# A change to a kernel

A Trainium2 kernel in raw Bass. Each change is traced through the code before it is run; then its result is given, and at the end why.

## The inputs

From the reference program:

~~~python
D_MODEL = 1024
BATCH = 1
SEQ = 1024
DEPTH = 1
HEAD_DIM = 64
ATTN_HEADS = 8
ATTN_KV_HEADS = 2
ATTN_GROUP = ATTN_HEADS // ATTN_KV_HEADS
RET_HEADS = 8
ATTN_WIDTH = ATTN_HEADS * HEAD_DIM
KV_WIDTH = ATTN_KV_HEADS * HEAD_DIM
RET_WIDTH = RET_HEADS * HEAD_DIM
MIX_WIDTH = ATTN_WIDTH + RET_WIDTH
IN_PROJ = ATTN_WIDTH + 2 * KV_WIDTH + 4 * RET_WIDTH
WINDOW = 128
BLOCK = 128
RET_CHUNK = 128
ROPE_THETA = 10000.0
D_FF = -(-8 * D_MODEL // (3 * 256)) * 256
EPS = 1e-6
NEG_INF = -1e30
DIL_GROUPS = ((128, 1), (512, 4), (2048, 16))
N_GROUPS = 3
HEADS_PER_GROUP = 4
N_ATTN_HEADS = N_GROUPS * HEADS_PER_GROUP
ATTN_W = N_ATTN_HEADS * HEAD_DIM
ATTN_OUT_W = HEADS_PER_GROUP * HEAD_DIM
BLK = 128
SGU_CHUNK = 128
SGU_GROUPS = 4
SGU_W = 512
SGU_GROUP_W = SGU_W // SGU_GROUPS
N_BRANCH = 2
IN_W = 3 * ATTN_W + 2 * SGU_W + N_BRANCH * D_MODEL
MEM_LEN = 256
MEM_HEADS = 4
MEM_HEAD_DIM = 128
MEM_W = MEM_HEADS * MEM_HEAD_DIM
D_FF_2 = -(-8 * D_MODEL // (3 * 256)) * 256
def setup_inputs(seed=0):
    out = dict(first_inputs(seed))
    for name, value in second_inputs(seed + 1).items():
        if name != "x":
            out[name + "_2"] = value
    return out
def setup_inputs(seed=0):
    import zlib
    import numpy as np
    out = dict(_drawn_inputs(seed))
    spreads = {}
    factors = {'q_norm_w': 8.0,
     'k_norm_w': 8.0,
     'attn_sink': 8.0,
     'ret_norm_w': 6.138,
     'ffn_norm_w': 3.774,
     'g_mix_2': 6.577,
     'b_gate_2': 4.126,
     'g_sgu_2': 8.0,
     'g_cross_2': 8.0,
     'g_mem_2': 8.0,
     'g_ffn_2': 13.162}
    for name, (base, spread) in spreads.items():
        noise = np.random.default_rng([zlib.crc32(name.encode()), seed]).standard_normal(out[name].shape)
        drawn = base * np.exp(spread * noise) if base else spread * noise
        out[name] = __import__('jax').numpy.asarray(drawn.astype(out[name].dtype))
    for name, factor in factors.items():
        out[name] = (out[name] * factor).astype(out[name].dtype)
    return out
~~~

## The kernel

This version passes the check below. Parts that the changes do not touch are left out, as marked.

~~~python
from contextlib import ExitStack
import numpy as np
import concourse.bass as bass
from concourse import mybir
F32 = mybir.dt.float32
F32R = mybir.dt.float32r
ACT = mybir.ActivationFunctionType
ALU = mybir.AluOpType
AX = mybir.AxisListType
P = 128
S = 1024
D = 1024
KT = D // P
HALF = 512
NB = S // P
FF = 2816
FT = FF // P
# ... lines 18 to 24 left out
N_FFN = 2 * FT + KT * len(PARTS)
# ... lines 26 to 34 left out
U_FFN2 = U_CO + 4
WO2_AT = [U_WO2 + t for t in (0, 1, 2, 3, 5, 7, 9, 11)]
MEM_AT = [U_WO2 + t for t in (4, 6, 8, 10, 12, 15, 17, 18)]
CQ_AT = [U_WO2 + t for t in (13, 14, 16, 19)]
WS_MID = dict(zip(WO2_AT + MEM_AT + CQ_AT, WO2_UNITS + MEM_UNITS + list(range(U_CQ, U_CO))))
UNITS = U_FFN2 + 2 * N_FFN
FFN_AT = (U_FFN1, U_FFN2 + N_FFN)
QUARTERS = ("A11", "A21", "A22", "A12")
GROUPS = ("P1", "P2", "P6", "P5", "P7", "P3", "P4")
D_GROUPS = ("P1", "P6", "P7", "P4", "P2", "P5", "P3")
# ... lines 45 to 53 stand in the diff
        seq.append(("fast", 2 + n // 7, GROUPS[n % 7]))
    seq += [("down", i, name) for at, i, name in downs if at >= 7 * FAST]
    return seq + [("last", LAST, "")]
SEQ = ffn_order()
def ffn_tables():
    done, slot, place, freed, after = {}, {}, {}, [], []
    n = 0
    def split(key, at, until):
        slot[key], place[key] = len(freed), at
        free = [freed[slot[k]] for k in slot if place[k] == at and k != key]
        after.append(max(after[-1:] + free[-1:] + [0]))
        freed.append(until)
    for kind, b, name in SEQ:
        if kind == "plain":
# ... lines 68 to 70 left out
            for q in QUARTERS:
                split((kind, b, q), len(freed) % 4, done[kind, b, "m" if q in ("A11", "A21") else "u1"])
        elif kind == "fast":
# ... lines 74 to 76 left out
        elif kind == "down":
# ... lines 78 to 88 left out
DONE, SLOT, PLACE, AFTER, N_DONE = ffn_tables()
N_SLOT = len(SLOT)
SLOT_OF = {n: key for key, n in SLOT.items()}
PIECE_OF = [("plain" if b < 2 else "fast", b, q) for b in range(FT) for q in QUARTERS]
PIECE = {key: r for r, key in enumerate(PIECE_OF)}
N_PIECE = len(PIECE)
D_LOADS = ("A11", "A21", "A22", "again", "A12")
D_PLACE = {"A11": 0, "A21": 1, "A22": 2, "again": 1, "A12": 1, 0: 0, 1: 2, 2: 1, 3: 0}
D_COUNT = {}
for _i in range(LAST):
    for _q in D_LOADS:
        D_COUNT["down", _i, _q] = 3 * _i + {"A21": 1, "again": 2, "A12": 3}[_q] if D_PLACE[_q] == 1 else _i + 1
D_COUNT.update({("last", LAST, 0): LAST + 1, ("last", LAST, 1): LAST + 1, ("last", LAST, 2): 3 * LAST + 1, ("last", LAST, 3): LAST + 2})
D_TOTAL = (LAST + 2, 3 * LAST + 1, LAST + 1)
D_AFTER = {"A11": "S4", "A21": "P3", "A22": "P5", 0: "S4", 1: "P5", 2: "P3"}
def ffn_loads():
    def end(kind, b, q):
        if kind == "plain":
            return SLOT[kind, b, q]
        return SLOT[kind, b, {"A11": "P6", "A21": "P7", "A22": "P4", "A12": "P3"}[q]]
    loads = [(end(*PIECE_OF[r - 6]) if r >= 6 else -1, r, key) for r, key in enumerate(PIECE_OF)]
    for n, (kind, i, q) in enumerate(D_COUNT):
        if q == "again":
            at = SLOT["down", i, "P7"]
        elif q == "A12":
            at = SLOT["down", i, "P4"]
        elif q == 3:
            at = SLOT["last", LAST, 0]
        elif i == 0:
            at = 9.5
        else:
            at = SLOT["down", i - 1, {"S4": "P2"}.get(D_AFTER[q], D_AFTER[q])] + .6
# ... lines 121 to 123 left out
OPERAND = {"P1": "B11", "P2": "B21", "P3": "B22", "P4": "T4", "P5": "T1", "P6": "T2", "P7": "T3"}
PART = {"B11": 0, "B21": 1, "B22": 2, "T1": 3, "T2": 4, "T3": 5, "T4": 6}
LAST_PART = {(0, 0): ("T2", "B11"), (0, 1): ("T4", "T3"), (1, 0): ("B21", "T1"), (1, 1): (None, "B22")}
N_HID, N_KEPT, N_SUMS, N_ADDED = 7 * LAST + 4, 4 * LAST + 2, 4 * LAST, 28 * LAST + 16
# ... lines 128 to 138 left out
NKEEP = 136
# ... lines 140 to 189 left out
    def at(self, back=0):
        v = self.n - back
        return v if self.reg is None else self.reg * self.per + v
# ... lines 193 to 205 left out
def program(nc, xT, memT, ws, vec, cst, rope, bias, wsp, bsg, outT):
# ... lines 207 to 210 left out
    with ctx:
# ... lines 212 to 220 left out
        WH = sb(ctx, "WH", [P, 2, 1024], F32R)
        WL = sb(ctx, "WL", [P, 2, 1024], F32R)
        VEC = sb(ctx, "VEC", [P, NVEC])
        CST = sb(ctx, "CST", [P, NKEEP])
        sb(ctx, "as_the_weights", [P, 32])
        ACC = sb(ctx, "ACC", [P, 2, HALF])
        SQ = sb(ctx, "SQ", [P, 2, HALF])
# ... lines 228 to 253 left out
        with ExitStack() as st:
            H = sb(st, "H", [P, KT, S])
            TR = sb(st, "TR", [P, 4, 6, HALF], F32R)
            PL = sb(st, "PL", [P, 7, HALF], F32R)
            PH = sb(st, "PH", [P, 2, HALF], F32R)
            RAWX = sb(st, "RAWX", [P, 2, HALF])
        with ExitStack() as st:
            sb(st, "gap8", [P, KT, S])
            sb(st, "gap9", [P, 4, 6, HALF])
            PV = sb(st, "PV", [P, 7, HALF])
        with ExitStack() as st:
            sb(st, "gap5", [P, KT, S])
            SC = sb(st, "SC", [P, 4, 6, HALF])
            BXH = sb(st, "BXH", [P, 4, HALF], F32R)
            BXL = sb(st, "BXL", [P, 4, HALF], F32R)
# ... lines 269 to 301 left out
        PS = ctx.enter_context(nc.psum_tensor("PS", [P, 8, HALF], F32))
        SB, OB, MB = 4, 6, 7
        IDENT, ONES = CST[:, 0:P], CST[:, P:NKEEP]
        def v(col, n=1):
            return VEC[:, col:col + n]
        def half(h):
            return slice(h * HALF, (h + 1) * HALF)
# ... lines 309 to 334 left out
        prod, w_sum, w_high, w_high0, w_low = map(sem, ("prod", "w_sum", "w_high", "w_high0", "w_low"))
# ... lines 336 to 338 left out
        p1_copied, u2_copied, p5_copied, c11_made, c22_made, c12_made, d_sum, h_sums, kept = map(sem, (
            "p1_copied", "u2_copied", "p5_copied", "c11_made", "c22_made", "c12_made", "d_sum", "h_sums", "kept"))
        th_made, gate_mul, hid_made, hid_high, hid_low, h_added = map(sem, (
            "th_made", "gate_mul", "hid_made", "hid_high", "hid_low", "h_added"))
# ... lines 343 to 440 left out
        def by_residue(dst, h, g):
            d = (1, 4, 16)[g]
            return dst.rearrange("p (r j) -> p j r", r=d)[:, h * (HALF // d):(h + 1) * (HALF // d), :]
# ... lines 444 to 453 left out
        WHS = WH[:].rearrange("p j (q c) -> p (j q) c", q=2)
        WLS = WL[:].rearrange("p j (q c) -> p (j q) c", q=2)
        TH2, P1C, S1 = SQ, ACC[:, 0], ACC[:, 1]
        U2C = XX[:, 0:HALF]
        def raw(r):
            return RAW4[:, r % 6] if r % 6 < 4 else RAWX[:, r % 6 - 4]
        def raw_of(kind, b, q):
            if kind in ("down", "last"):
                at = D_PLACE[q] + 1
                return XX[:, HALF * at:HALF * (at + 1)]
            return raw(PIECE[kind, b, q])
        def raw_loaded(eng, f, kind, b, q):
            if kind in ("down", "last"):
                eng.wait_ge(raw_down[D_PLACE[q]], 16 * (D_TOTAL[D_PLACE[q]] * f + D_COUNT[kind, b, q]))
                return
            r = PIECE[kind, b, q]
            before = len(range(r % 6, N_PIECE, 6)) * f
            eng.wait_ge(raw_ring[r % 6], 16 * (before + r // 6 + 1))
        def weight(s):
            kind, b, name = SLOT_OF[s]
            if kind in ("plain", "last"):
                return raw_of(kind, b, name)
            if name == "P5":
                return S1 if kind == "fast" else raw_of(kind, b, "A22")
            if name == "P4" and kind == "down":
                return raw_of(kind, b, "again")
            return raw_of(kind, b, {"P1": "A11", "P6": "A11", "P2": "A12", "P7": "A21", "P4": "A22", "P3": "A12"}[name])
# ... lines 481 to 489 left out
        def fast_input(name, kt):
            if name == "P1":
# ... lines 492 to 496 left out
            if name == "P5":
                return XH[:, kt, half(1)], XL[:, kt, half(1)]
            n = {"P6": 0, "P7": 2, "P4": 4}[name]
# ... lines 500 to 505 left out
        OF_SUM = {"P5": "S1", "P6": "S2", "P7": "S3", "P3": "S4"}
        @block.sync
        def _(sp):
# ... lines 509 to 517 left out
            def raw_freed(f, kind, b, q):
                if kind == "fast" and q == "A11":
                    sp.wait_ge(w_sum, 4 * (FAST * f + b - 2) + SUM_AT["S4"])
                name = q if kind == "plain" else {"A11": "P6", "A21": "P7", "A22": "P4", "A12": "P3"}[q]
                sp.wait_ge(w_low, N_SLOT * f + SLOT[kind, b, name] + 1)
            def down_freed(f, b, q):
                if q in ("again", "A12"):
                    sp.wait_ge(w_low, N_SLOT * f + SLOT["down", b, "P7" if q == "again" else "P4"] + 1)
                elif q == 3:
                    sp.wait_ge(w_low, N_SLOT * f + SLOT["last", b, 0] + 1)
                elif b == 0:
                    sp.wait_ge(t_split, 16 * f + 16)
                elif D_AFTER[q] == "S4":
                    sp.wait_ge(d_sum, 4 * (LAST * f + b - 1) + SUM_AT["S4"])
                else:
                    sp.wait_ge(w_low, N_SLOT * f + SLOT["down", b - 1, D_AFTER[q]] + 1)
            def ffn(f, u0):
                for kind, b, q in LOADS:
                    if kind in ("down", "last"):
# ... lines 537 to 542 left out
                        else:
                            u += 4 * (q in ("A21", "A22", "again"))
                            c += P * (q in ("A12", "A22", "again"))
                            src, parts = ws[u:u + 4, :, c:c + P], 4
                        sp.dma_start(raw_of(kind, b, q).rearrange("p (u c) -> p u c", u=parts),
# ... lines 548 to 555 left out
                    u = FFN_AT[f] + sum(2 * m + KT for m in PARTS[:n]) + 2 * (b - 8 * n) + (q in ("A21", "A22"))
                    c = HALF * (q in ("A12", "A22"))
                    sp.dma_start(raw(r), ws[u][:, c:c + HALF]).then_inc(raw_ring[r % 6], 16)
# ... lines 559 to 576 left out
        def _(pool):
            def split_unit(i, j, wait_used):
# ... lines 579 to 581 left out
                for q in range(2):
                    c = slice(512 * q, 512 * q + 512)
                    pool.tensor_tensor(WH[:, j, c], WRAW[:, j, c], ONES[:, 0:1].to_broadcast((P, 512)), ALU.mult).then_inc(hi_split, 1)
# ... lines 585 to 610 left out
                for j in range(2):
                    split_unit(i, j, True)
            def low_part(f, s):
                at = PLACE[SLOT_OF[s]]
                pool.tensor_tensor(WLS[:, at], weight(s), WHS[:, at].bitcast(F32), ALU.subtract).then_inc(w_low, 1)
            def plain(f, b, u0):
                for q in QUARTERS:
                    s = SLOT["plain", b, q]
                    if s < 4:
                        unit_done(pool, u0 - 2 + s // 2)
# ... lines 621 to 629 stand in the diff
                raw_loaded(pool, f, "fast", b, "A21")
                raw_loaded(pool, f, "fast", b, "A22")
                pool.tensor_tensor(S1, raw_of("fast", b, "A21"), raw_of("fast", b, "A22"), ALU.add).then_inc(w_sum, 1)
            def third_sum(f, b):
                a11, a21 = raw_of("fast", b, "A11"), raw_of("fast", b, "A21")
                raw_loaded(pool, f, "fast", b, "A11")
                pool.wait_ge(w_sum, 4 * (FAST * f + b - 2) + SUM_AT["S1"])
                pool.tensor_tensor(a21, a11, a21, ALU.subtract).then_inc(w_sum, 1)
            def fast(f, b, name):
                at = FAST * f + b - 2
                a11, a12 = raw_of("fast", b, "A11"), raw_of("fast", b, "A12")
                s = SLOT["fast", b, name]
# ... lines 642 to 648 stand in the diff
                    pool.wait_ge(w_sum, 4 * at + SUM_AT["S3"])
                    pool.tensor_tensor(a11, S1, a11, ALU.subtract).then_inc(w_sum, 1)
                if name == "P2":
                    pool.wait_ge(w_low, N_SLOT * f + s + 1)
                    pool.wait_ge(w_sum, 4 * at + SUM_AT["S2"])
                    pool.tensor_tensor(a12, a12, a11, ALU.subtract).then_inc(w_sum, 1)
                if name == "P3" and b + 1 < FT:
# ... lines 656 to 675 stand in the diff
                if name == "P2":
                    pool.wait_ge(w_low, N_SLOT * f + s + 1)
# ... lines 678 to 684 stand in the diff
                        fast(f, b, name)
                    elif kind == "down":
                        down(f, b, name)
# ... lines 688 to 694 stand in the diff
                    pool.wait_ge(squared, base + n + 1)
                    pool.wait_ge(summed, base + n)
                    pool.tensor_tensor(ACC[:, 0], ACC[:, 0], SQ[:, n % 2], ALU.add).then_inc(summed, 1)
            ffn(0, U_FFN1)
            i = U_FFN1 // 2
            for j in range(2):
                pool.wait_ge(raw_in[j], 16 * i + 16)
                for q in range(2):
                    c = slice(512 * q, 512 * q + 512)
                    pool.wait_ge(prod, DONE["last", LAST, 9 + 4 * j + 2 * q])
                    pool.tensor_tensor(WH[:, j, c], WRAW[:, j, c], ONES[:, 0:1].to_broadcast((P, 512)), ALU.mult).then_inc(hi_split, 1)
# ... lines 706 to 712 left out
        def _(pe):
            nm = Count(m_full)
            def products(bank, j, kts, rh, rl, wcol=0, cols=HALF, hook=None, split=None):
                for n, kt in enumerate(kts):
# ... lines 717 to 759 left out
            def norm_sums(k, h):
                pe.wait_ge(summed, 2 * h + 2 if not k else 16 * k + 4 if h else 16 * k - 4 if k in (2, 5) else 16 * k + 3)
                for b in range(4 * h, 4 * h + 4):
                    last = pe.matmul(PS[:, MB, b:b + 1], ACC[:, b // 4, blk(b % 4)], ONES[:, 0:1], start=True, stop=True)
                last.then_inc(col_sum, 1)
            def norm_spread(k, h):
                pe.wait_ge(inv_root, 2 * k + h + 1)
                for b in range(4 * h, 4 * h + 4):
                    last = pe.matmul(PS[:, OB + h, blk(b % 4)], STAT[:, 8 + b:9 + b].to_broadcast((P, P)), IDENT,
# ... lines 769 to 823 left out
            def after1(g):
# ... lines 825 to 841 left out
                elif kind == "v":
# ... lines 843 to 897 left out
            for g in range(4, 44):
# ... lines 899 to 902 left out
                def hook(kt):
# ... lines 904 to 908 left out
                    elif done < g - 1 and kt in ((5, 7) if g == 4 else (2, 5) if s < 1 else (6,)):
# ... lines 910 to 946 left out
            def r_spreads(n):
# ... lines 948 to 951 left out
                elif n >= 4:
                    pe.wait_ge(r_copied, NB)
                for b in range(4):
                    for hh in range(2):
                        c = 8 * j + 2 * b + hh
                        last = pe.matmul(PS[64 * hh:64 * hh + 64, r_bank(n), blk(b)],
                                         r_stat(h)[:, c:c + 1].to_broadcast((P, 64)), IDENT, start=True, stop=True)
# ... lines 959 to 993 left out
            def ffn(f, u0, xs, k):
                split = N_SLOT * f
                BEGIN = "P1", "P5", "P2"
                def three(bank, at, c, xh, xl, start, stop, on=False):
                    w = slice(c, c + P)
                    pe.matmul(PS[:, bank], WHS[:, at, w], xh, start=start and not on, stop=False, skip_group_check=on)
                    pe.matmul(PS[:, bank], WHS[:, at, w], xl, start=False, stop=False, skip_group_check=on)
                    return pe.matmul(PS[:, bank], WLS[:, at, w], xh, start=False, stop=stop, skip_group_check=on)
                def plain(b):
# ... lines 1003 to 1010 left out
                    for h in range(2):
                        for kt in range(KT):
# ... lines 1013 to 1015 left out
                            for m in range(2):
                                s = SLOT["plain", b, QUARTERS[m] if kt < 4 else QUARTERS[3 - m]]
# ... lines 1018 to 1023 left out
                                pe.matmul(PS[:, bank], WHS[:, s % 4, w], xh, start=(kt == 0), stop=False)
# ... lines 1025 to 1027 left out
                                last = pe.matmul(PS[:, bank], WHS[:, s % 4, w], xl, start=False, stop=(kt == KT - 1))
                                if kt == KT - 1 or (h, kt, m) == (1, 3, 1):
                                    last.then_inc(prod, 1)
                def fast(b, name):
                    at = FAST * f + b - 2
                    bank = {"P2": 1, "P5": 2, "P3": 2}.get(name, chain_bank(b))
                    if name == "P1":
                        pe.wait_ge(hid_made, 44 * f + 2 * (b - 2) + 2)
# ... lines 1036 to 1039 left out
                    if name == "P5" and b > 2:
                        pe.wait_ge(c12_made, at)
                    if name == "P7":
# ... lines 1043 to 1045 left out
                    if name == "P4":
# ... lines 1047 to 1049 left out
                    for kt in range(4):
                        if b == 2 and name in ("P5", "P7", "P6", "P4"):
                            pe.wait_ge(t_split, 16 * f + 4 * kt + {"P5": 1, "P7": 2, "P6": 3, "P4": 4}[name])
                        xh, xl = fast_input(name, kt)
                        last = three(bank, PLACE[key], kt * P, xh, xl, kt == 0, kt == 3, name not in BEGIN)
                    last.then_inc(prod, 1)
                def down(i, name):
                    key = "down", i, name
                    low = part(OPERAND[name])
                    n = 7 * i + D_GROUPS.index(name)
                    pe.wait_ge(hid_low, N_HID * f + n + 1)
                    if n == 0:
                        pe.wait_ge(hid_made, 44 * f + 4)
                    pe.wait_ge(w_low, split + SLOT[key] + 1)
                    for t in range(4):
                        if n:
                            pe.wait_ge(h_added, N_ADDED * f + 4 * (n - 1) + t + 1)
                        three(4 + t, PLACE[key], t * P, PH[:, n % 2], low, True, True,
                              name not in BEGIN).then_inc(prod, 1)
                def last_outputs():
                    pe.wait_ge(hid_low, N_HID * (f + 1) - 1)
                    pe.wait_ge(hid_made, 44 * (f + 1))
                    for o in range(16):
                        t, h = down_tile(o)
                        key = "last", LAST, t // 2
# ... lines 1075 to 1081 left out
                        last.then_inc(prod, 1)
                        if o == 11:
                            norm_sums(k + 1, 0)
                for kind, b, name in SEQ:
                    if kind == "plain":
                        plain(b)
                    elif kind == "fast":
                        fast(b, name)
                    elif kind == "down":
                        down(b, name)
# ... lines 1092 to 1098 left out
            def scores2(s):
# ... lines 1100 to 1108 left out
                elif (s - 32) % 16 == 1:
# ... lines 1110 to 1122 left out
            def values2(s):
# ... lines 1124 to 1135 left out
                for n, c in ((1, 6), (2, 0)):
                    for hh in range(2):
                        r = slice(64 * hh, 64 * hh + 64)
                        last = pe.matmul(PS[r, OB, blk(n)], stat2(s, c + hh).to_broadcast((P, 64)), IDENT,
# ... lines 1140 to 1174 left out
            for k, (u, h) in enumerate(SLOTS):
# ... lines 1176 to 1232 left out
            for n in range(1, 4):
# ... lines 1234 to 1236 left out
                if n == 1:
                    pe.wait_ge(mem_sq, 1)
                    for b in range(2):
                        for kt in range(KT):
                            last = pe.matmul(PS[:, MB, b:b + 1], XX[:, kt * MEM + b * P:kt * MEM + (b + 1) * P], ONES[:, 0:1],
                                             start=(kt == 0), stop=(kt == KT - 1))
                    last.then_inc(mem_sum, 1)
                if n == 2:
                    pe.wait_ge(mem_inv, 1)
                    for b in range(2):
                        last = pe.matmul(PS[:, MB, blk(b)], STAT[:, 42 + b:43 + b].to_broadcast((P, P)), IDENT,
# ... lines 1248 to 1289 left out
            def turn3(c):
# ... lines 1291 to 1293 left out
                elif c == 1:
# ... lines 1295 to 1341 left out
        def _(act):
# ... lines 1343 to 1357 left out
            def norm_high(k, first=0, last=16):
                for n in range(first, last):
# ... lines 1360 to 1363 left out
                    high(XH[:, n % 8, half(n // 8)], XX[:, (n % 2) * HALF:(n % 2 + 1) * HALF])
# ... lines 1365 to 1378 left out
            act.dma_start(ONES, cst[:, C_ONE:C_ONE + NKEEP - P]).then_inc(vec_in, 16)
# ... lines 1380 to 1433 left out
            def after1(g):
# ... lines 1435 to 1447 left out
                elif kind == "v":
# ... lines 1449 to 1561 left out
                            act.activation(SQ[:, h], H[:, 2 * i + j, half(h)], ACT.Square).then_inc(squared, 1)
                            nsq.n += 1
                nsq.end(3)
                last_squares(u0, k)
            def vm_copy(n):
                act.wait_ge(vm_turned, n + 1)
                act.activation(VM[:, :, blk(n)], PS[:, 4, 0:2 * P].rearrange("p (a b) -> p a b", a=2),
                               ACT.Copy).then_inc(vm_copied, 1)
            def ffn(f, k):
                hid, bases = 44 * f, N_DONE * f
                sums, keeps = N_SUMS * f, N_KEPT * f
# ... lines 1573 to 1579 stand in the diff
                    elif kind == "fast":
                        act.wait_ge(w_sum, 4 * (FAST * f + b - 2) + SUM_AT[OF_SUM[name]])
                    else:
                        act.wait_ge(d_sum, 4 * (LAST * f + b) + SUM_AT[OF_SUM[name]])
                    act.activation(WHS[:, PLACE[SLOT_OF[s]]], weight(s), ACT.Copy).then_inc(w_high, 1)
                def high_parts(done):
                    for s in range(12, N_SLOT):
                        if AFTER[s] == done:
                            high_part(s)
                def tanh(b, h, src):
                    i = (b - 1) // 2
                    if b % 2:
                        act.wait_ge(kept, keeps + 4 * i + 1 + h)
                    elif b:
                        act.wait_ge(kept, keeps + 4 * i + 3 + h)
                        act.wait_ge(h_sums, sums + 4 * i + 4 - h)
                    act.activation(TH2[:, h], src, ACT.Tanh, scale=0.5).then_inc(th_made, 1)
                def keep(name, h):
                    act.activation(value(name), TH2[:, h], ACT.Copy).then_inc(kept, 1)
                def part_high(n):
                    i, name = n // 7, OPERAND[D_GROUPS[n % 7]]
                    if name in ("B21", "B22"):
                        act.wait_ge(kept, keeps + 4 * i + (3 if name == "B21" else 4))
                    else:
                        act.wait_ge(h_sums, sums + 4 * i + {"B11": 1, "T1": 4, "T3": 2, "T2": 4, "T4": 4}[name])
                    act.activation(PH[:, n % 2], value(name), ACT.Copy).then_inc(hid_high, 1)
                def last_high(n, h, src):
                    act.activation(last_part(n, h)[0], src, ACT.Copy).then_inc(hid_high, 1)
                def t_highs(kt):
                    base = 16 * f + 4 * kt
                    act.wait_ge(t_made, base + 1)
                    act.activation(XH[:, kt, half(1)], XX[:, 0:HALF], ACT.Copy).then_inc(t_high, 1)
                    act.wait_ge(t_made, base + 4)
                    for n, at in ((1, 2), (2, 0), (3, 4)):
                        act.activation(TR[:, kt, at], XX[:, HALF * n:HALF * (n + 1)], ACT.Copy).then_inc(t_high, 1)
                for n in range(16):
                    kt, h = n % 8, n // 8
                    if n == 2:
                        norm_root(k, 1)
                    act.wait_ge(scaled, nsc.n + 1)
                    nsc.n += 1
                    high(plain_input(kt, h)[0], scaled_input(kt, h))
# ... lines 1622 to 1644 stand in the diff
                    at, chain = FAST * f + b - 2, PS[:, chain_bank(b)]
                    act.wait_ge(prod, bases + DONE["fast", b, name])
                    if name == "P1":
                        if b > 2:
                            act.wait_ge(hid_made, hid + 2 * b - 1)
                        act.activation(P1C, chain, ACT.Copy).then_inc(p1_copied, 1)
# ... lines 1651 to 1657 stand in the diff
                    if name == "P6":
                        if b > 2:
                            act.wait_ge(gate_mul, hid + 2 * b)
                        act.activation(U2C, chain, ACT.Copy).then_inc(u2_copied, 1)
# ... lines 1662 to 1680 stand in the diff
                    if name == "P3" and i + 1 < LAST:
                        keep("B22", 1)
                    if n < 7 * LAST:
                        part_high(n)
# ... lines 1685 to 1690 stand in the diff
                        fast(b, name)
                    elif kind == "down":
                        down(b, name)
                    else:
                        for o in range(16):
                            act.wait_ge(h_added, N_ADDED * (f + 1) - 16 + o + 1)
                            act.wait_ge(summed, nsq.n - 1)
                            t, h = down_tile(o)
                            act.activation(SQ[:, nsq.n % 2], H[:, t, half(h)], ACT.Square).then_inc(squared, 1)
                            nsq.n += 1
# ... lines 1701 to 1713 left out
            def evacuate2(k):
# ... lines 1715 to 1731 left out
                elif kind in "su":
# ... lines 1733 to 1833 left out
            for n in range(16):
                if n == 8 or n % 8 == 7:
                    act.wait_ge(merged, 15 + n // 8)
                elif n < 8:
# ... lines 1838 to 1937 left out
        def _(dve):
# ... lines 1939 to 1946 left out
            def add_squares():
                h = nsm.n % 2
                dve.wait_ge(squared, nsm.at() + 1)
                dve.tensor_tensor(ACC[:, h], ACC[:, h], SQ[:, h], ALU.add).then_inc(summed, 1)
# ... lines 1951 to 1965 left out
            def norm_scale(k, gain):
                for n in range(17):
                    if n < 16:
# ... lines 1969 to 1975 left out
                        dve.scalar_tensor_tensor(out=XX[:, (n % 2) * HALF:(n % 2 + 1) * HALF], in0=H[:, kt, half(h)],
# ... lines 1977 to 1979 left out
                    if n:
# ... lines 1981 to 1983 left out
                        low(XL[:, m % 8, half(m // 8)], XX[:, (m % 2) * HALF:(m % 2 + 1) * HALF],
# ... lines 1985 to 1996 left out
            def x_sums(q):
                dve.wait_ge(squared, q + 1)
                sq, acc = x_squares(q), ACC[:, q // 2]
                link(dve.tensor_tensor(sq[:, 0:2], sq[:, 0:2], sq[:, 2:4], ALU.add))
                a = sq[:, 0]
                if q % 2:
                    dve.wait_ge(summed, q)
                    link(dve.tensor_tensor(acc, acc, a, ALU.add))
                    a = acc
                dve.tensor_tensor(acc, a, sq[:, 1], ALU.add).then_inc(summed, 1)
# ... lines 2007 to 2017 left out
            def rooted1(g):
# ... lines 2019 to 2024 left out
                elif KIND1[SLOTS1[g - 2][0]] == "v":
                    dve.wait_ge(m_full, MF[g - 2])
                elif KIND1[SLOTS1[g - 2][0]] == "g":
# ... lines 2028 to 2031 left out
            def finish1(g):
# ... lines 2033 to 2038 left out
                if kind == "g":
                    dve.wait_ge(gate_th, g - 2 * U_RG + 1)
                    dve.scalar_tensor_tensor(out=RG[:, u - U_RG, half(h)], in0=r, scalar=1.0, in1=a,
                                             op0=ALU.add, op1=ALU.mult).then_inc(gated, 1)
# ... lines 2043 to 2051 left out
                if kind == "q":
                    j = u - U_Q1
                    dve.tensor_tensor(Q1[:, j, half(h)], a, r, ALU.add).then_inc(proj_done, 1)
# ... lines 2055 to 2058 left out
                elif kind == "k":
                    dve.tensor_tensor(K1[:, half(h)], a, r, ALU.add).then_inc(proj_done, 1)
                else:
                    dst = RK[:, u - U_RK, half(h)] if kind == "r" else RQ[:, u - U_RQ, half(h)]
                    dve.tensor_tensor(dst, a, r, ALU.add).then_inc(proj_done, 1)
# ... lines 2064 to 2072 left out
            def soft1a(s):
# ... lines 2074 to 2086 left out
                for hh in range(2):
                    ins = dve.scalar_tensor_tensor(out=p[:, hh], in0=PS[:, SB + hh, 0:nk], scalar=query_norm(j, b, 2)[:, hh:hh + 1],
                                                   in1=XX[:, off:off + nk], op0=ALU.mult, op1=ALU.add)
# ... lines 2090 to 2096 left out
            def soft1b(s):
                nk = window(step1(s)[0])[1] * P
                dve.wait_ge(exped, s + 1)
                link(dve.tensor_tensor(stat(s, 6), stat(s, 6), stat(s, 8), ALU.add))
# ... lines 2101 to 2123 left out
            def r_fold(t):
# ... lines 2125 to 2140 left out
                dve.tensor_tensor(dst, TST[:], kv, ALU.add).then_inc(r_state, 1)
# ... lines 2142 to 2216 left out
            def add_result(t, h, bank, use):
                dve.wait_ge(full[bank], use + 1)
                x = H[:, t, half(h)]
                dve.tensor_tensor(x, x, PS[:, bank], ALU.add).then_inc(free[bank], 1)
            def residual(u0, k=None):
                sums = k is not None
                with dve.Fori(0, 3 if sums else 4) as i:
                    if sums:
                        nsm.loop(i, 4)
                    for j in range(2):
                        for h in range(2):
# ... lines 2228 to 2230 left out
                            dve.tensor_tensor(t, t, PS[:, bank], ALU.add).then_inc(free[bank], 1)
                            if sums:
                                dve.wait_ge(squared, nsm.at() + 1)
                                dve.tensor_tensor(ACC[:, h], ACC[:, h], SQ[:, h], ALU.add).then_inc(summed, 1)
# ... lines 2235 to 2244 left out
            def ffn(f, k, gain):
                hid, bases = 44 * f, N_DONE * f
# ... lines 2247 to 2263 left out
                def t_sums(kt):
                    base = 16 * f + 4 * kt
                    t1, t3, t2, t4 = (XX[:, HALF * n:HALF * (n + 1)] for n in range(4))
# ... lines 2267 to 2277 left out
                    for n, (t, at) in enumerate(((t3, 2), (t2, 0), (t4, 4))):
                        dve.wait_ge(t_high, base + n + 2)
                        dve.tensor_tensor(TR[:, kt, at + 1], t, TR[:, kt, at].bitcast(F32), ALU.subtract).then_inc(t_split, 1)
                def gate(b, h, x):
                    dve.wait_ge(th_made, hid + 2 * b + h + 1)
                    dve.scalar_tensor_tensor(out=TH2[:, h], in0=TH2[:, h], scalar=1.0, in1=x, op0=ALU.add,
                                             op1=ALU.mult).then_inc(gate_mul, 1)
                def hidden(b, h, x):
                    dve.wait_ge(gate_mul, hid + 2 * b + h + 1)
                    dve.scalar_tensor_tensor(out=TH2[:, h], in0=TH2[:, h], scalar=0.5, in1=x, op0=ALU.mult,
                                             op1=ALU.mult).then_inc(hid_made, 1)
                def part_low(n):
                    name = OPERAND[D_GROUPS[n % 7]]
                    dve.wait_ge(hid_high, highs + n + 1)
                    dve.tensor_tensor(part(name), value(name), PH[:, n % 2].bitcast(F32), ALU.subtract).then_inc(hid_low, 1)
                def last_low(n, h, src):
                    hi, lo = last_part(n, h)
                    dve.wait_ge(hid_high, highs + 7 * LAST + 2 * n + h + 1)
                    dve.tensor_tensor(lo, src, hi.bitcast(F32), ALU.subtract).then_inc(hid_low, 1)
                def first_sum(i):
                    dve.wait_ge(kept, keeps + 4 * i + 2)
                    dve.tensor_tensor(value("T1"), value("T3"), value("B11"), ALU.subtract).then_inc(h_sums, 1)
                def other_sums(i):
                    dve.wait_ge(hid_made, hid + 4 * i + 4)
                    dve.wait_ge(h_sums, sums + 4 * i + 1)
                    dve.tensor_tensor(value("T3"), TH2[:, 1], value("T3"), ALU.subtract).then_inc(h_sums, 1)
                    dve.tensor_tensor(value("T2"), TH2[:, 1], value("T1"), ALU.subtract).then_inc(h_sums, 1)
                    dve.wait_ge(h_sums, sums + 4 * i + 3)
                    dve.tensor_tensor(value("T4"), TH2[:, 0], value("T2"), ALU.subtract).then_inc(h_sums, 1)
                def plain_half(b, h):
                    gate(b, h, PS[:, 4 * b + h])
                    dve.wait_ge(prod, bases + DONE["plain", b, ("u0", "u1")[h]])
                    hidden(b, h, PS[:, 4 * b + 2 + h])
                plain_half(0, 0)
                t_sums(0)
# ... lines 2313 to 2332 stand in the diff
                        dve.tensor_tensor(P1C, P1C, chain, ALU.add).then_inc(c22_made, 1)
                    if name == "P3":
                        dve.wait_ge(prod, bases + DONE["fast", b, name])
                        dve.wait_ge(u2_copied, at + 1)
                        dve.tensor_tensor(U2C, U2C, PS[:, 2], ALU.add).then_inc(c12_made, 1)
                    if name == "P4":
                        gate(b, 1, U2C)
                        dve.wait_ge(c22_made, at + 1)
# ... lines 2341 to 2349 stand in the diff
                        dve.wait_ge(prod, bases + DONE["down", i, name, t])
                        outs = {"P2": (0, 0), "P1": (0, 0), "P6": (0, 1), "P7": (1, 1), "P4": (1, 0), "P5": (1, 1), "P3": (0, 1)}
                        up, h = outs[name]
                        x = H[:, 4 * up + t, half(h)]
                        dve.tensor_tensor(x, x, PS[:, 4 + t], ALU.add).then_inc(h_added, 1)
                    n = 7 * i + D_GROUPS.index(name) + 2
                    if name == "P5" and i + 1 < LAST:
                        first_sum(i + 1)
                    if n < 7 * LAST:
                        part_low(n)
# ... lines 2360 to 2365 stand in the diff
                    dve.wait_ge(w_low, N_SLOT * f + SLOT["fast", FT - 1, "P5"] + 1)
                    dve.wait_ge(hid_made, hid + 44)
                    clear_sums()
                    base = 16 * (k + 1) + 4 - 16
                    for o in range(17):
                        if o < 16:
                            t, h = down_tile(o)
                            dve.wait_ge(prod, bases + DONE["last", LAST, o])
                            dve.tensor_tensor(H[:, t, half(h)], H[:, t, half(h)], PS[:, o % 4], ALU.add).then_inc(h_added, 1)
                        if o >= 9:
# ... lines 2376 to 2379 left out
                            dve.tensor_tensor(ACC[:, 1], ACC[:, 1], SQ[:, (o - 1) % 2], ALU.add).then_inc(summed, 1)
                        if o == 13:
                            norm_inverse(k + 1, 0)
                for kind, b, name in SEQ[2:]:
                    if kind == "fast":
                        fast(b, name)
                    elif kind == "down":
                        down(b, name)
# ... lines 2388 to 2395 left out
            def soft2(s):
# ... lines 2397 to 2405 left out
                dve.tensor_tensor(p, PS[:, SB:SB + 2, 0:nk], BIAS[:, g % 2, 2 * j:2 * j + 2, 2 * P - nk:2 * P],
                                  ALU.add).then_inc(masked, 1)
# ... lines 2408 to 2410 left out
            def merge2(s):
# ... lines 2412 to 2435 left out
                dve.tensor_tensor(yz, yz, match(part), ALU.add).then_inc(o_out, 1)
                dve.wait_ge(o_out, s + 1)
            def gelu_a(k):
# ... lines 2439 to 2441 left out
                dve.scalar_tensor_tensor(out=SQ[:, h], in0=SQ[:, h], scalar=1.0, in1=PS[:, bank], op0=ALU.add,
                                         op1=ALU.mult).then_inc(gelu_arg, 1)
            def gelu_b(k):
# ... lines 2445 to 2452 left out
                dve.scalar_tensor_tensor(out=dst, in0=SQ[:, h], scalar=1.0, in1=PS[:, bank], op0=ALU.add,
# ... lines 2454 to 2461 left out
            def mix(n):
                gi, h = n // 2, n % 2
                dve.wait_ge(m_full, mb_before(49) + n + 1)
                dve.scalar_tensor_tensor(out=VS[:, 4 * h:4 * h + 4, blk(gi)],
                                         in0=PS[:, MB].rearrange("p (a b) -> p a b", a=4), scalar=v(V_GSGU + gi),
                                         in1=BSG[:, gi].unsqueeze(1).broadcast_to((P, 4, P)), op0=ALU.mult,
                                         op1=ALU.add).then_inc(mix_read, 1)
# ... lines 2469 to 2513 left out
            for i in range(8):
                u = U_GATE + 3 * i + 2
                j = u % 2
                for h in range(2):
# ... lines 2518 to 2522 left out
                    dve.scalar_tensor_tensor(out=t0, in0=t0, scalar=1.0, in1=PS[:, 2 * j + h], op0=ALU.add,
                                             op1=ALU.mult).then_inc(free[2 * j + h], 1)
                    dve.scalar_tensor_tensor(out=t1, in0=t1, scalar=1.0, in1=PS[:, 4 + h], op0=ALU.add,
                                             op1=ALU.mult).then_inc(free[4 + h], 1)
                    dve.wait_ge(free[4 + h], uses[u][4 + h] + 1)
                    dve.tensor_tensor(mg(i)[:, half(h)], t0, t1, ALU.add).then_inc(merged, 1)
# ... lines 2529 to 2602 left out
def ffn_units(gate, up, down):
    out, at = [], 0
    g, u = tiles(gate), tiles(up)
    for n in PARTS:
        out.append(np.stack([g[at:at + n], u[at:at + n]], 1).reshape(2 * n, P, 1024))
        out.append(pad(tiles(down[at * P:(at + n) * P])))
# ... lines 2609 to 2676 left out
~~~

## The check

Each version is built for the chip and then run in the instruction-level simulator with its race detector on. The run must end, and the outputs must be finite and agree with the reference within bounds. A version can fail by a data race, a semaphore race, a deadlock, NaN or inf, wrong values, a read of memory that it has not written, or a refusal by the build. The simulator fills memory that was never written with NaN and refuses most reads of bytes that still belong to an earlier tile.

## Change 1, to the kernel above

~~~diff
--- before.py
+++ after.py
@@ -45,9 +45,10 @@
 FAST = FT - 2
 DOWNS = FT // 2
 LAST = DOWNS - 1
-D_LAG = 3
 def ffn_order():
-    downs = [(14 * i + D_LAG + 2 * d, i, name) for i in range(LAST) for d, name in enumerate(D_GROUPS)]
+    def at(n):
+        return 7 * FAST if n >= 7 * LAST - 2 else 2 * n + max(3, 7 - n // 2)
+    downs = [(at(7 * i + d), i, name) for i in range(LAST) for d, name in enumerate(D_GROUPS)]
     seq = [("plain", 0, ""), ("plain", 1, "")]
     for n in range(7 * FAST):
         seq += [("down", i, name) for at, i, name in downs if at == n]
@@ -621,9 +622,12 @@
                     else:
                         pool.wait_ge(prod, N_DONE * f + AFTER[s])
                     raw_loaded(pool, f, "plain", b, q)
-                    pool.tensor_tensor(WHS[:, s % 4], weight(s), ONES[:, 0:1].to_broadcast((P, HALF)),
-                                       ALU.mult).then_inc(w_high0, 1)
-                    pool.wait_ge(w_high0, 8 * f + s + 1)
+                    if b == 0:
+                        pool.tensor_tensor(WHS[:, s % 4], weight(s), ONES[:, 0:1].to_broadcast((P, HALF)),
+                                           ALU.mult).then_inc(w_high0, 1)
+                        pool.wait_ge(w_high0, 4 * f + s + 1)
+                    else:
+                        pool.wait_ge(w_high, (N_SLOT - 4) * f + s - 3)
                     low_part(f, s)
             def first_sum(f, b):
                 pool.wait_ge(w_low, N_SLOT * f + (SLOT["fast", b - 1, "P5"] + 1 if b > 2 else 8))
@@ -642,7 +646,7 @@
                 if b == 2 and name == "P1":
                     first_sum(f, b)
                     third_sum(f, b)
-                pool.wait_ge(w_high, (N_SLOT - 8) * f + s - 7)
+                pool.wait_ge(w_high, (N_SLOT - 4) * f + s - 3)
                 low_part(f, s)
                 if name == "P1":
                     pool.wait_ge(w_low, N_SLOT * f + s + 1)
@@ -656,20 +660,20 @@
                     first_sum(f, b + 1)
                 if name == "P4" and b + 1 < FT:
                     third_sum(f, b + 1)
+            def down_first_sum(f, i):
+                raw_loaded(pool, f, "down", i, "A21")
+                raw_loaded(pool, f, "down", i, "A22")
+                a21, a22 = raw_of("down", i, "A21"), raw_of("down", i, "A22")
+                pool.tensor_tensor(a22, a21, a22, ALU.add).then_inc(d_sum, 1)
             def down(f, i, name):
                 at = LAST * f + i
                 a11, a21, a22, a12 = (raw_of("down", i, q) for q in QUARTERS)
                 s = SLOT["down", i, name]
+                pool.wait_ge(w_high, (N_SLOT - 4) * f + s - 3)
+                low_part(f, s)
                 if name == "P1":
-                    raw_loaded(pool, f, "down", i, "A21")
-                    raw_loaded(pool, f, "down", i, "A22")
-                    pool.tensor_tensor(a22, a21, a22, ALU.add).then_inc(d_sum, 1)
-                    raw_loaded(pool, f, "down", i, "A11")
                     pool.wait_ge(d_sum, 4 * at + SUM_AT["S1"])
                     pool.tensor_tensor(a21, a11, a21, ALU.subtract).then_inc(d_sum, 1)
-                pool.wait_ge(w_high, (N_SLOT - 8) * f + s - 7)
-                low_part(f, s)
-                if name == "P1":
                     pool.wait_ge(w_low, N_SLOT * f + s + 1)
                     pool.wait_ge(d_sum, 4 * at + SUM_AT["S3"])
                     pool.tensor_tensor(a11, a22, a11, ALU.subtract).then_inc(d_sum, 1)
@@ -678,7 +682,9 @@
                     pool.wait_ge(d_sum, 4 * at + SUM_AT["S2"])
                     pool.tensor_tensor(a12, a12, a11, ALU.subtract).then_inc(d_sum, 1)
             def ffn(f, u0):
-                for kind, b, name in SEQ:
+                for n, (kind, b, name) in enumerate(SEQ):
+                    if SEQ[n + 1:n + 2] and SEQ[n + 1][0] == "down" and SEQ[n + 1][2] == "P1":
+                        down_first_sum(f, SEQ[n + 1][1])
                     if kind == "plain":
                         plain(f, b, u0)
                     elif kind == "fast":
@@ -688,7 +694,7 @@
                     else:
                         for q in range(4):
                             s = SLOT["last", b, q]
-                            pool.wait_ge(w_high, (N_SLOT - 8) * f + s - 7)
+                            pool.wait_ge(w_high, (N_SLOT - 4) * f + s - 3)
                             low_part(f, s)
                 base = 16 * (2 + 3 * f) - 12
                 for n in range(8):
@@ -1573,7 +1579,7 @@
                 def high_part(s):
                     kind, b, name = SLOT_OF[s]
                     act.wait_ge(prod, bases + AFTER[s])
-                    if kind == "last":
+                    if kind in ("plain", "last"):
                         raw_loaded(act, f, kind, b, name)
                     elif name in ("P1", "P2", "P4"):
                         raw_loaded(act, f, kind, b, {"P1": "A11", "P2": "A12", "P4": "A22" if kind == "fast" else "again"}[name])
@@ -1622,23 +1628,25 @@
                 act.wait_ge(prod, bases + DONE["plain", 0, "g0"])
                 tanh(0, 0, PS[:, 0])
                 t_highs(0)
+                high_part(4)
+                high_part(5)
                 act.wait_ge(prod, bases + DONE["plain", 0, "g1"])
                 tanh(0, 1, PS[:, 1])
+                high_part(6)
+                high_part(7)
                 t_highs(1)
                 t_highs(2)
                 high_part(8)
                 high_part(9)
+                act.wait_ge(hid_made, hid + 2)
+                keep("B11", 0)
+                keep("T3", 1)
                 t_highs(3)
                 high_part(10)
                 high_part(11)
-                act.wait_ge(prod, bases + DONE["plain", 1, "m"])
-                act.wait_ge(hid_made, hid + 2)
-                keep("B11", 0)
-                keep("T3", 1)
                 for h in range(2):
                     act.wait_ge(prod, bases + DONE["plain", 1, ("g0", "g1")[h]])
                     tanh(1, h, PS[:, 4 + h])
-                part_high(0)
                 act.wait_ge(hid_made, hid + 3)
                 keep("B21", 0)
                 def fast(b, name):
@@ -1651,7 +1659,6 @@
                         if b == 2:
                             act.wait_ge(hid_made, hid + 4)
                             keep("B22", 1)
-                            part_high(1)
                     if name == "P2":
                         act.wait_ge(c11_made, at + 1)
                         tanh(b, 0, P1C)
@@ -1662,19 +1669,27 @@
                     if name == "P5":
                         act.wait_ge(gate_mul, hid + 2 * b + 1)
                         act.activation(P1C, PS[:, 2], ACT.Copy).then_inc(p5_copied, 1)
+                        if b == 2:
+                            part_high(0)
+                            part_high(1)
                     if name == "P3":
                         act.wait_ge(c12_made, at + 1)
                         tanh(b, 1, U2C)
-                    if name == "P4":
+                    if name == "P4" and b % 2:
                         act.wait_ge(hid_made, hid + 2 * b + 2)
                         if b == FT - 1:
-                            for h in range(2):
-                                last_high(1, h, TH2[:, h])
+                            last_high(1, 0, TH2[:, 0])
                         else:
-                            keep("B21" if b % 2 else "B11", 0)
+                            keep("B21", 0)
                     high_parts(DONE["fast", b, name])
                 def down(i, name):
+                    if i and name == "P7":
+                        act.wait_ge(hid_made, hid + 4 * i + 6)
+                        keep("B11", 0)
                     act.wait_ge(prod, bases + DONE["down", i, name, 3])
+                    if i == 0 and name == "P1":
+                        act.wait_ge(hid_made, hid + 6)
+                        keep("B11", 0)
                     n = 7 * i + D_GROUPS.index(name) + 2
                     if name == "P7":
                         keep("T3", 1)
@@ -1685,6 +1700,8 @@
                     if i + 1 == LAST and name == "P2":
                         last_high(0, 0, value("B11"))
                         last_high(0, 1, value("T3"))
+                    if i + 1 == LAST and name == "P5":
+                        last_high(1, 1, TH2[:, 1])
                     high_parts(DONE["down", i, name, 3])
                 for kind, b, name in SEQ[2:]:
                     if kind == "fast":
@@ -2313,20 +2330,22 @@
                 plain_half(0, 1)
                 for kt in range(1, 4):
                     t_sums(kt)
-                first_sum(0)
-                part_low(0)
                 for h in range(2):
                     plain_half(1, h)
-                other_sums(0)
-                part_low(1)
                 def fast(b, name):
                     at, chain = FAST * f + b - 2, PS[:, chain_bank(b)]
                     if name == "P2":
                         dve.wait_ge(prod, bases + DONE["fast", b, name])
                         dve.wait_ge(p1_copied, at + 1)
                         dve.tensor_tensor(P1C, P1C, PS[:, 1], ALU.add).then_inc(c11_made, 1)
+                        if b == 2:
+                            first_sum(0)
+                            other_sums(0)
                     if name == "P6":
                         gate(b, 0, P1C)
+                        if b == 2:
+                            part_low(0)
+                            part_low(1)
                     if name == "P7":
                         dve.wait_ge(prod, bases + DONE["fast", b, name])
                         dve.wait_ge(p5_copied, at + 1)
@@ -2341,9 +2360,7 @@
                         hidden(b, 1, P1C)
                         dve.wait_ge(prod, bases + DONE["fast", b, name])
                         hidden(b, 0, chain)
-                        if b == FT - 1:
-                            last_low(1, 0, TH2[:, 0])
-                        elif b % 2:
+                        if b % 2 and b < FT - 1:
                             other_sums(b // 2)
                 def down(i, name):
                     for t in range(4):
@@ -2360,6 +2377,8 @@
                     if i + 1 == LAST and name == "P2":
                         last_low(0, 0, value("B11"))
                         last_low(0, 1, value("T3"))
+                    if i + 1 == LAST and name == "P5":
+                        last_low(1, 0, TH2[:, 0])
                     if i + 1 == LAST and name == "P3":
                         last_low(1, 1, TH2[:, 1])
                 def last_outputs():
~~~

### Trace

1. Hunks in order.
- `ffn_order`: `D_LAG` gives way to `at(n)`, so SEQ, SLOT, AFTER and LOADS move.
- Pool `plain`: high parts of plain 1 (slots 4 to 7) leave Pool for ACT; `w_high0` base becomes 4f, `w_high` base (N_SLOT-4)f.
- Pool `fast` and the last loop: the same `w_high` base.
- Pool `down`: `down_first_sum` is issued one SEQ item earlier, and `low_part` goes before S2.
- ACT `high_part`: "plain" also waits on its load.
- ACT prologue: high_part(4) to high_part(7) added; `keep` and `part_high` moved.
- ACT `fast`/`down`: `keep("B11")`, `last_high` and part_high(0), part_high(1) moved.
- DVE: `first_sum(0)`, `other_sums(0)`, part_low(0), part_low(1) and `last_low(1,0)` moved.

2. Constants: FT=22, FAST=20, LAST=10, N_SLOT = 8+140+70+4 = 222. `at(n)` for n=0..8 gives 7, 9, 10, 12, 13, 15, 16, 18, 19, and from n=8 on it is 2n+3. n=67 gives 137; n=68 and n=69 give 140 and go to the tail through `at >= 7 * FAST`. The old value was 14i+3+2d = 2n+3, so only the first eight entries and the last two moved. Downs at index n are placed before fast item n. The local function `at` does not clash with the comprehension's own `at`.

3. Is `w_high` counted correctly? ACT now produces slots 4 to 221, which is 218 = N_SLOT-4 per ffn. Slot 4 needs count 1 = s-3, and slot 221 needs 218. `w_high0` has four increments per ffn, and Pool waits `4 * f + s + 1`. These agree. Whether another engine waits on `w_high0` stands in left-out lines.

4. Can the early ACT highs block? high_part(4) and high_part(5) wait for plain 0's "m" products; high_part(6) and high_part(7) wait for "u1". tanh(0,1) is issued before the latter two, so DVE's plain_half(0,1) is not held up by them. The t_highs that follow wait on t_sums, which DVE issues after that half. No cycle appears in the printed lines.

5. Pool `down`: does removing `raw_loaded(..., "A11")` leave A11 unordered? Slot P1's `high_part` does `raw_loaded(act, f, kind, b, {"P1": "A11", ...})`, and Pool waits for that `w_high` before `low_part` and before `a21 = a11 - a21`. The load is ordered through ACT. In `down_first_sum`, A21 and A22 are waited for directly. For i=1 the sum is issued before ("fast",4,"P3") at index 17, after down 0 P3 at index 16, whose `low_part` frees A21's place. This closes.

6. First block on ACT and DVE, b=2. DVE P2 issues c11_made, then first_sum(0) (kept>=2, met by the prologue) and other_sums(0) (hid_made>=4, h_sums>=1). That gives h_sums=4. ACT's tanh(2,0) waits for kept>=3 and h_sums>=4, both available. DVE P6 does gate(2,0), then part_low(0), which needs hid_high>=1. ACT gives it after P5, whose wait is gate_mul>=5, which is gate(2,0) itself, already issued. PE P5 waits on c12_made only for b>2. No cycle here.

7. `keep` order for i=1. ACT down(0,P1), before index 7, waits hid_made>=6 from fast(2,P4) at index 6, then keeps B11 (kept=5). PE's P1 products already imply hid_low>=1, hence first_sum(0) and part_low(0) finished with B11. tanh(3,0) at index 8 wants kept>=5. down(0,P7), before index 10, keeps T3 (kept=6), and tanh(3,1) at index 12 wants 6. These close. For i>=1, down(i,P7) stands before index 14i+7, after hidden(2i+2) at 14i+6, so its wait 4i+6 is met.

8. Do `first_sum(i+1)` and `other_sums(i+1)` still come in order on DVE? `first_sum` stays in `down`: `if name == "P5" and i + 1 < LAST: first_sum(i + 1)`. `other_sums` stays in `fast` P4: `if b % 2 and b < FT - 1: other_sums(b // 2)`.
- Middle trip, i=1: P5 is n=12, index 27; fast(5,P4) is index 27 as well, and the down is placed before it. first_sum(2) precedes other_sums(2).
- First trip, i=0: P5 is n=5, and at(5) = 10 + max(3, 7-2) = 15. fast(3,P4) is index 7·1+6 = 13. DVE therefore reaches other_sums(1) at item 13, while first_sum(1) stands before item 15. The old schedule gave 3+10 = 13, before the fast item.

9. Does other_sums(1) truly need first_sum(1)? Its lines are `dve.wait_ge(hid_made, hid + 4 * i + 4)`, i.e. 8, met by hidden(3,0) just before, and `dve.wait_ge(h_sums, sums + 4 * i + 1)`, i.e. h_sums>=5 with f=0. Increments of `h_sums` come from first_sum (one) and other_sums (three). The only ones issued before are first_sum(0) and other_sums(0), total 4. The fifth is first_sum(1), later on the same DVE instruction stream. The Trainium skill's architecture page gives each engine one instruction stream with its own program counter, and its PSUM page calls the VectorE queue strict FIFO, so a later instruction cannot satisfy the earlier wait. DVE stops there for ever.

10. Could another engine lift the count? In the printed code `h_sums` is incremented only in these two DVE helpers; ACT only waits on it in `tanh` and `part_high`. With DVE stopped, down 0's P2 sums into H are the last it issued; down(0,P5) on DVE never runs, c11_made for b=4 never comes, and ACT then waits in fast(4,P2) at the latest. The whole kernel stalls.

11. Tail, briefly. Down 9 P2 at index 137 gives part_high(69), last_high(0,0) and last_high(0,1); fast(21,P4) gives last_high(1,0) into part B21, already read by P2; down P5 gives last_high(1,1). The counts 71, 72, 73, 74 match `last_low`'s waits. last_low(1,0) writes part T1 after DVE waited for P5's products. The move fits the new tail; `last_part`'s target for `None` is left out.

12. Weighing. No race or unwritten read was found on the way to item 13 of ffn 0. The stall of step 9 is certain on every schedule, because both the wait and its only remaining increment lie in program order on DVE, the wait first. The forecast is a deadlock at DVE's other_sums(1), in the first ffn.

Verdict before the run: it deadlocks (chance of passing: 4 in 100).

### Result

The version deadlocked.

~~~text
DeadlockException: Deadlock detected!
simulate(): machine quiescent with 42 timeline(s) still parked — deadlock:
  core 0 I-1066: parked on SemWait { wait: SyncWait { sync_type: semaphore, id: 187, ant_name: Some("w_high"), wait_mode: sem_ge_imm, wait_value: Some(29), wait_reg: None }, receive_overhead_ns: 35 }
  core 0 I-153: parked on SemWait { wait: SyncWait { sync_type: semaphore, id: 189, ant_name: Some("w_low"), wait_mode: sem_ge_imm, wait_value: Some(35), wait_reg: None }, receive_overhead_ns: 0 }
  core 0 I-18405: parked on SemWait { wait: SyncWait { sync_type: semaphore, id: 209, ant_name: Some("h_sums"), wait_mode: sem_ge_imm, wait_value: Some(5), wait_reg: None }, receive_overhead_ns: 8 }
  core 0 I-23717: parked on SemWait { wait: SyncWait { sync_type: semaphore, id: 209, ant_name: Some("h_sums"), wait_mode: sem_ge_imm, wait_value: Some(5), wait_reg: None }, receive_overhead_ns: 7 }
[cut]
~~~

## Trying a fix

Steps 8 and 9 found this fault: the parked `h_sums` wait for 5 is DVE's in `other_sums(1)`, issued before `first_sum(1)`. T1 is free only after down 0's P5, so a repair must move `other_sums(1)` behind `first_sum(1)`, keeping the new schedule.

~~~diff
--- before.py
+++ after.py
@@ -2361,5 +2361,5 @@
                         dve.wait_ge(prod, bases + DONE["fast", b, name])
                         hidden(b, 0, chain)
-                        if b % 2 and b < FT - 1:
+                        if b % 2 and 3 < b < FT - 1:
                             other_sums(b // 2)
                 def down(i, name):
@@ -2373,4 +2373,6 @@
                     if name == "P5" and i + 1 < LAST:
                         first_sum(i + 1)
+                        if i == 0:
+                            other_sums(1)
                     if n < 7 * LAST:
                         part_low(n)
~~~

DVE now reaches the fifth `h_sums` increment before waiting for it, and the total stays four per trip. The down P5 item stands before fast(4,P2), where ACT's `tanh(4, 0)` waits for `h_sums` 8, so `TH2` of block 3 survives until the sums are made. T2, T3 and T4 were already used. From trip 1 on the order is unchanged. The untested tail, with P5 and P3 after the last fast item, remains the main risk. Chance of passing: 78 in 100.

The patched version passed the check.

The run confirms the new order of the two helpers and the moved tail in one schedule; the patched version was not run on a chip. The patch cures the fault. It gives up computing the three sums of `other_sums(1)` at fast(3, "P4"). If the new schedule need not be kept, an `at(5)` of at most 13 would restore the order too. The message shows two `h_sums` waits at 5. That T1 is busy until P5 rests partly on left-out lines.

## Why change 1 failed

The rule is that an in-order engine cannot be released by its own later instruction; it comes from the code's counts and the skill's PSUM page, which calls the VectorE queue strict FIFO. The starting kernel was protected by `D_LAG`: 3 + 2·5 = 13 put down(0, "P5") before fast item 13. A chip would hang too (not run).

The trace in hindsight. The forecast was right. Steps 8 and 9 decided it.

Step 5 is false in one name: "before ("fast",4,"P3") at index 17". 17 = 7·2 + 3 and `GROUPS[3]` is "P5", so it is fast(4, "P5"); the ordering argument is unaffected. Step 1 misdescribes one move: Pool's `low_part` already stood before S2 (`a11 = a22 - a11`), and the change puts it before S3 (`a21 = a11 - a21`) as well; step 5 has that order right.

Step 10's bound for ACT, "fast(4,P2) at the latest", holds: by the code ACT parks just before it, in part_high(7) of down(0, "P5"), which likely is the second `h_sums` wait. Step 11 left the `None` target of `LAST_PART` open, and step 3 left open other waits on `w_high0`; the deadlock tests neither, and the patched version passed with both as they stand. No second fault showed.

To carry over. When a schedule formula changes per entry, recompute for the first, a middle and the last trip the order of each producer and the wait it must precede on the same in-order engine. A schedule that replaces the fixed lag which held such a pair together may fail only on the first trip.
